# A change to a kernel

A Trainium2 kernel in Tile for eight cores. Each change is traced through the code before it is run; then its result is given, and at the end why.

## The inputs

From the reference program:

~~~python
D_MODEL = 1024
BATCH = 1
SEQ = 1024
DEPTH = 2
MEM_LEN = 256
N_EVEN = (DEPTH + 1) // 2
N_ODD = DEPTH // 2
EPS = 1e-6
A_HEADS = 4
A_WIDTH = D_MODEL // 2
HEAD_DIM = A_WIDTH // A_HEADS
IDX_HEADS = 16
IDX_DIM = 64
TOPK_MAX = 256
Q_BLOCK = 128
ROPE_THETA = 500000.0
POOL_WINDOWS = (2, 4, 8, 16)
B_WIDTH = D_MODEL - A_WIDTH
POOL_GROUP = B_WIDTH // len(POOL_WINDOWS)
AB_SIZES = (A_WIDTH, A_WIDTH, A_WIDTH, B_WIDTH, IDX_HEADS * IDX_DIM, IDX_HEADS, IDX_DIM)
IN_AB = sum(AB_SIZES)
AB_SPLITS = [int(s) for s in np.cumsum(AB_SIZES)[:-1]]
D_CONV = D_MODEL
CONV_WIDTH = 31
C_HEADS = 4
C_HEAD_DIM = D_MODEL // C_HEADS
D_FF = -(-8 * D_MODEL // (3 * 256)) * 256
kernel_name = 'hybrid_dsa_pool_conformer_trunk'
~~~

## The kernel

This version passes the check below.

~~~python
import numpy as np
import concourse.bass as bass
from concourse import mybir
F32 = mybir.dt.float32
BF = mybir.dt.bfloat16
H16 = mybir.dt.float16
AF = mybir.ActivationFunctionType
OP = mybir.AluOpType
AX = mybir.AxisListType
PSUM = bass.MemoryType.PSUM
NEG = -1.0e30
EPS = 1e-6
ROUNDS = 12
D0 = 0.5006
def input_shard_spec():
    c8 = ("core_b", "hbm")
    a8 = ("core_a", "core_b", "hbm")
    return {
        "x": (None, a8, None),
        "cross_wk": ("core_a", None, c8),
        "cross_wv": ("core_a", None, c8),
        "norm_mem": ("core_a", None),
        "cross_q_norm": ("core_a", None),
        "cross_k_norm": ("core_a", None),
        "conv_dw_w": (None, None, a8),
        "conv_dw_b": (None, a8),
        "ffn_w_gate": (None, None, a8),
        "ffn_w_up": (None, None, a8),
        "ffn_w_down": (None, a8, None),
    }
def _tables():
    t = np.arange(1024, dtype=np.float32)
    tab = np.zeros((1024, 128), np.float32)
    def cs(half):
        rot = 2 * half
        inv = (np.float32(500000.0) ** (-np.arange(half, dtype=np.float32) * np.float32(2.0) / np.float32(rot))).astype(np.float32)
        ang = (t[:, None] * inv[None, :]).astype(np.float32)
        return np.cos(ang.astype(np.float64)).astype(np.float32), np.sin(ang.astype(np.float64)).astype(np.float32)
    c, s = cs(16)
    tab[:, 0:16], tab[:, 16:32] = c, s
    c, s = cs(8)
    tab[:, 32:40], tab[:, 40:48] = c, s
    tab[:, 48] = t
    tab[:, 49] = np.where(t < 256, 2.0 ** -11, 3.0e38)
    tab[:, 50] = np.where(t < 128, 0.0, 1.0)
    tab[:, 51:59] = np.arange(8)[None, :]
    i = np.arange(16)
    for g in range(4):
        w = 2 ** (g + 1)
        for r in range(8):
            tab[r * 128:(r + 1) * 128, 64 + g * 16:80 + g * 16] = 1.0 / np.minimum(r * 128 + i + 1, w)
    return tab
def kernel(tc, ins, outs):
    nc = tc.nc
    out = outs[0]
    tab_d = nc.inline_tensor(_tables(), name="pos_tab")
    id_d = nc.inline_tensor(np.eye(128, dtype=np.float32), name="ident_tab")
    kidx_d = nc.inline_tensor(np.arange(1024).astype(np.float32)[None, :], name="kidx_tab")
    from contextlib import ExitStack
    es = ExitStack()
    with es:
        P = lambda name, bufs=1, **k: es.enter_context(tc.tile_pool(name=name, bufs=bufs, **k))
        con = P("con")
        wp = P("wp", 4)
        fwp = P("fw")
        wk2 = P("work", 2)
        sm = P("small", 3)
        per = P("per")
        gp = P("gp", 2)
        ps = P("ps", 3, space=PSUM)
        ps1 = P("ps1", 2, space=PSUM)
        def big(shape, dtype=F32):
            return ps.tile(shape, dtype, name="big", tag="big")
        def one(shape, dtype=F32):
            return ps1.tile(shape, dtype, name="one", tag="one")
        def xst(dtype=F32):
            return wk2.tile([128, 512], dtype, name="xs", tag="xs", bufs=3)
        def small(n, name):
            return sm.tile([128, n], F32, name=name, tag=name)
        x_bf = con.tile([128, 1024], BF, name="x_bf")
        for hf in range(2):
            nc.sync.dma_start(out=x_bf[:, hf * 512:(hf + 1) * 512], in_=ins["x"][0, :, hf * 512:(hf + 1) * 512])
        ident = con.tile([128, 128], F32, name="ident")
        nc.scalar.dma_start(out=ident[:], in_=id_d[:, :])
        def gain(name, l, eng=None):
            t = gp.tile([128, 1024], BF, name="gain", tag="gain")
            (eng or nc.gpsimd).dma_start(out=t[:], in_=ins[name][l, :].partition_broadcast(128))
            return t
        g_mix0 = gain("norm_mix", 0, nc.scalar)
        W = ins["w_in_ab"][0, :, :].rearrange("(k p) n -> p k n", p=128)
        wik = con.tile([128, 8, 80], BF, name="wik")
        nc.sync.dma_start(out=wik[:], in_=W[:, :, 3072:3152])
        pidg = nc.gpsimd.partition_id()
        pids = nc.sync.partition_id()
        pidv = nc.vector.partition_id()
        tab = con.tile([128, 128], F32, name="tab")
        nc.gpsimd.dma_start(out=tab[:], in_=tab_d[bass.ds(pidg * 128, 128), :])
        def rowb(name, ap, n, dtype=BF):
            t = con.tile([128, n], dtype, name=name)
            nc.gpsimd.dma_start(out=t[:], in_=ap.partition_broadcast(128))
            return t
        gk = rowb("gk", ins["a_k_norm"][0, :], 128)
        gq = rowb("gq", ins["a_q_norm"][0, :], 128)
        id_h = con.tile([128, 128], H16, name="id_h")
        id_b = con.tile([128, 128], BF, name="id_b")
        ones_c = con.tile([128, 1], F32, name="ones_c")
        nc.vector.memset(ones_c[:], 1.0)
        mhalf = con.tile([128, 16], F32, name="mhalf")
        nc.vector.memset(mhalf[:], -0.5)
        colrows = con.tile([128, 128], BF, name="colrows")
        nc.vector.memset(colrows[:], 0.0)
        h = con.tile([128, 1024], F32, name="h")
        ik_s = per.tile([128, 256], BF, name="ik_s")
        ik_a = per.tile([128, 8, 256], BF, name="ik_a")
        k_s = per.tile([128, 1024], BF, name="k_s")
        k_a = per.tile([128, 8, 1024], BF, name="k_a")
        v_s = per.tile([128, 512], H16, name="v_s")
        v_a = per.tile([128, 8, 512], H16, name="v_a")
        uh_s = per.tile([128, 64], H16, name="uh_s")
        uh_a = per.tile([128, 8, 64], H16, name="uh_a")
        xgB = per.tile([128, 8, 512], H16, name="xgB")
        yr = per.tile([128, 8, 128], H16, name="yr")
        mk_s = per.tile([128, 1024], BF, name="mk_s")
        mk_a = per.tile([128, 8, 1024], BF, name="mk_a")
        mv_s = per.tile([128, 512], H16, name="mv_s")
        mv_a = per.tile([128, 8, 512], H16, name="mv_a")
        GR = [list(range(8))]
        blk = {}
        def block(n, tiles):
            if "es" in blk:
                blk["es"].close()
            blk["es"] = es.enter_context(ExitStack())
            blk["cc"] = blk["es"].enter_context(tc.collective(replica_groups=GR, shared_outs=[t[:] for t in tiles], sems=n))
            blk["i"] = 0
        def sem():
            blk["i"] += 1
            return blk["cc"], blk["cc"].sems[blk["i"] - 1]
        block(6, (ik_a, k_a, v_a, uh_a, mk_a, mv_a))
        def gather(dst, src):
            cc, s = sem()
            inc = cc.remote_dma_broadcast_einops(dst, src, remote_sem=s, repeat="R p f -> S p R f")
            cc.wait_inc(s, inc, acquire=[dst])
        def a2a(dst, src):
            cc, s = sem()
            inc = cc.remote_dma_broadcast_einops(dst, src, remote_sem=s, rearrange="R P S F -> S P R F")
            cc.wait_inc(s, inc, acquire=[dst])
        def rsq(dst, src, mul, add):
            n = src.shape[1]
            t = sm.tile([128, 16], F32, name="rsq_t", tag="rsq_t")
            nc.vector.tensor_scalar(out=t[:, 0:n], in0=src, scalar1=mul, scalar2=add, op0=OP.mult, op1=OP.add)
            nc.gpsimd.tensor_tensor(out=dst, in0=t[:, 0:n], in1=mhalf[:, 0:n], op=OP.pow)
        def junk(n):
            t = wk2.tile([128, 1024], BF, name="junk", tag="junk", bufs=1)
            return t[:, 0:n]
        def row_rstd(src):
            ss = small(2, "ss")
            for hf in range(2):
                nc.scalar.activation(out=junk(512), in_=src[:, hf * 512:(hf + 1) * 512], func=AF.Square, scale=1.0 / 32.0, accum_out=ss[:, hf:hf + 1])
            t = small(1, "sst")
            nc.vector.tensor_scalar(out=t[:], in0=ss[:, 0:1], scalar1=ss[:, 1:2], scalar2=EPS, op0=OP.add, op1=OP.add)
            r = small(1, "rstd")
            nc.gpsimd.tensor_tensor(out=r[:], in0=t[:], in1=mhalf[:, 0:1], op=OP.pow)
            return r
        def evac(psrc, outs_, sl):
            if "hi" in outs_:
                d = sl(outs_["hi"])
                nc.scalar.copy(out=d, in_=psrc)
                nc.vector.tensor_tensor(out=sl(outs_["lo"]), in0=psrc, in1=d, op=OP.subtract)
            if "h16" in outs_:
                nc.scalar.copy(out=sl(outs_["h16"]), in_=psrc)
        def norm_T(src, gain, outs_, col0=0):
            rstd = row_rstd(src)
            for hf in range(2):
                xs = xst()
                nc.vector.scalar_tensor_tensor(out=xs[:], in0=src[:, hf * 512:(hf + 1) * 512], scalar=rstd[:],
                                               in1=gain[:, hf * 512:(hf + 1) * 512], op0=OP.mult, op1=OP.mult)
                pt = one([128, 4, 128])
                for c in range(4):
                    nc.tensor.transpose(pt[:, c, :], xs[:, c * 128:(c + 1) * 128], ident[:])
                evac(pt[:], outs_, lambda t: t[:, hf * 4:(hf + 1) * 4, col0:col0 + 128])
        def norm_G(src, gain, dsts):
            rstd = row_rstd(src)
            xs_ = wk2.tile([128, 1024], H16, name="p", tag="p")
            xg_ = wk2.tile([128, 8, 128], H16, name="pTs", tag="pTs")
            for hf in range(2):
                xs = xs_[:, hf * 512:(hf + 1) * 512]
                nc.vector.scalar_tensor_tensor(out=xs, in0=src[:, hf * 512:(hf + 1) * 512], scalar=rstd[:],
                                               in1=gain[:, hf * 512:(hf + 1) * 512], op0=OP.mult, op1=OP.mult)
                pt = one([128, 4, 128], H16)
                for c in range(4):
                    nc.tensor.transpose(pt[:, c, :], xs[:, c * 128:(c + 1) * 128], id_h[:])
                xg_s = xg_[:, hf * 4:(hf + 1) * 4, :]
                if hf == 0:
                    nc.scalar.copy(out=xg_s, in_=pt[:])
                else:
                    nc.vector.tensor_copy(out=xg_s, in_=pt[:])
                gather(dsts[hf][:], xg_s.rearrange("p a b -> p (a b)"))
        def wtile():
            return wp.tile([128, 4096], BF, name="w", tag="w")
        e0 = es.enter_context(ExitStack())
        L0 = e0.enter_context(tc.tile_pool(name="L0", bufs=1))
        acc = L0.tile([128, 1024], F32, name="acc")
        iqT = L0.tile([128, 16, 128], BF, name="iqT")
        qhi = L0.tile([128, 4, 128], BF, name="qhi")
        qlo = L0.tile([128, 4, 128], BF, name="qlo")
        abT = L0.tile([128, 8, 128], H16, name="abT")
        rsL = {n: L0.tile([128, 4], F32, name="rs_" + n) for n in "kq"}
        wts = L0.tile([128, 16], F32, name="wts")
        xhi = L0.tile([128, 8, 128], BF, name="xhi")
        xlo = L0.tile([128, 8, 128], BF, name="xlo")
        xe = xgB[:, 2:4, :].rearrange("p a (b c) -> p (a b) c", b=4)
        mb_ = L0.tile([128, 1024], F32, name="mb_")
        s16 = xgB[:, 4:6, :].rearrange("p a b -> p (a b)")
        j16 = xgB[:, 6:8, :].rearrange("p a b -> p (a b)")
        m16 = xgB[:, 0:2, :].rearrange("p a (b c) -> p (a b) c", b=4)
        poT = yr[:, 0:4, :]
        def f4(shape):
            return L0.tile(shape, F32, name="f4", tag="f4", bufs=3)
        def wcols(a, b):
            t = wtile()
            v = t[:].rearrange("p (k n) -> p k n", k=8)
            nc.sync.dma_start(out=v[:, :, 0:b - a], in_=W[:, :, a:b])
            return v
        norm_T(x_bf[:], g_mix0, {"hi": xhi, "lo": xlo})
        def proj(dst, wv, n):
            for si, s in enumerate([xhi, xlo]):
                for k in range(8):
                    nc.tensor.matmul(dst, lhsT=s[:, k, :], rhs=wv[:, k, 0:n], start=(si == 0 and k == 0), stop=(si == 1 and k == 7))
        def rope(x1, x2, half, c0, n, eng):
            cosv = tab[:, c0:c0 + half].unsqueeze(1).to_broadcast([128, n, half])
            sinv = tab[:, c0 + half:c0 + 2 * half].unsqueeze(1).to_broadcast([128, n, half])
            t1, t2, t3, t4 = [wk2.tile([128, n, half], F32, name="rt%d" % i, tag="rt%d" % i, bufs=1) for i in range(4)]
            eng.tensor_tensor(out=t1[:], in0=x1, in1=cosv, op=OP.mult)
            eng.tensor_tensor(out=t2[:], in0=x2, in1=sinv, op=OP.mult)
            eng.tensor_tensor(out=t3[:], in0=x2, in1=cosv, op=OP.mult)
            eng.tensor_tensor(out=t4[:], in0=x1, in1=sinv, op=OP.mult)
            eng.tensor_tensor(out=x1, in0=t1[:], in1=t2[:], op=OP.subtract)
            eng.tensor_tensor(out=x2, in0=t3[:], in1=t4[:], op=OP.add)
        pk = one([128, 80])
        proj(pk[:], wik, 80)
        nc.scalar.mul(out=wts[:], in_=pk[:, 0:16], mul=1.0 / 32.0)
        ikr = wk2.tile([128, 2, 64], F32, name="ikr", tag="ikr", bufs=1)
        nc.vector.tensor_copy(out=ikr[:, 0, :], in_=pk[:, 16:80])
        rope(ikr[:, 0:1, 0:8], ikr[:, 0:1, 8:16], 8, 32, 1, nc.vector)
        nc.vector.tensor_copy(out=ikr[:, 1, :], in_=ikr[:, 0, :])
        pt = one([128, 128])
        nc.tensor.transpose(pt[:], ikr[:].rearrange("p a b -> p (a b)"), ident[:])
        evac(pt[:], {"hi": ik_s, "lo": ik_s[:, 128:256]}, lambda t: t[:, 0:128])
        gather(ik_a[:], ik_s[:])
        def heads(w0, gain, normalize, dst_hi, dst_lo, name):
            wv = wcols(w0, w0 + 512)
            pp = one([128, 512])
            proj(pp[:], wv, 512)
            ssq = small(4, "ssq")
            for hh in range(4):
                nc.scalar.activation(out=junk(128), in_=pp[:, hh * 128:(hh + 1) * 128], func=AF.Square, accum_out=ssq[:, hh:hh + 1])
            rs = rsL[name]
            row = xst()[:].rearrange("p (a b) -> p a b", a=4)
            if normalize:
                rsq(rs[:], ssq[:], 1.0 / 128, EPS)
                for hh in range(4):
                    nc.vector.scalar_tensor_tensor(out=row[:, hh, :], in0=pp[:, hh * 128:(hh + 1) * 128], scalar=rs[:, hh:hh + 1],
                                                   in1=gain[:], op0=OP.mult, op1=OP.mult)
            else:
                rsq(rs[:], ssq[:], 1.0, 128 * EPS)
                nc.vector.tensor_tensor(out=row, in0=pp[:].rearrange("p (a b) -> p a b", a=4),
                                        in1=gain[:].unsqueeze(1).to_broadcast([128, 4, 128]), op=OP.mult)
            rope(row[:, :, 0:16], row[:, :, 16:32], 16, 0, 4, nc.vector)
            pt = one([128, 4, 128])
            for hh in range(4):
                nc.tensor.transpose(pt[:, hh, :], row[:, hh, :], ident[:])
            evac(pt[:], {"hi": dst_hi, "lo": dst_lo}, lambda t: t)
            return rs
        for hf in range(2):
            iq2 = f4([128, 8, 2, 64])
            wv = wcols(2048 + hf * 512, 2560 + hf * 512)
            pp = one([128, 512])
            proj(pp[:], wv, 512)
            pv = pp[:].rearrange("p (a b) -> p a b", a=8)
            nc.scalar.copy(out=iq2[:, :, 0, :], in_=pv)
            nc.vector.tensor_copy(out=iq2[:, :, 1, :], in_=pv)
            v32 = iq2[:].rearrange("p a b c -> p (a b) c")
            rope(v32[:, :, 0:8], v32[:, :, 8:16], 8, 32, 16, nc.vector)
            for g in range(2):
                g8 = hf * 8 + g * 4
                pt = one([128, 4, 128])
                for c in range(4):
                    nc.tensor.transpose(pt[:, c, :], iq2[:, g * 4 + c, :, :].rearrange("p a b -> p (a b)"), ident[:])
                nc.scalar.copy(out=iqT[:, g8:g8 + 4, :], in_=pt[:])
                nc.vector.tensor_tensor(out=iqT[64:128, g8:g8 + 4, :], in0=pt[64:128, :, :], in1=iqT[64:128, g8:g8 + 4, :], op=OP.subtract)
        kidx = f4([128, 1024])
        nc.gpsimd.dma_start(out=kidx[:], in_=kidx_d[0, :].partition_broadcast(128))
        nc.vector.tensor_scalar(out=mb_[:], in0=kidx[:], scalar1=tab[:, 48:49], scalar2=NEG, op0=OP.is_gt, op1=OP.mult)
        heads(512, gk, True, k_s[:, 0:512].rearrange("p (a b) -> p a b", a=4), k_s[:, 512:1024].rearrange("p (a b) -> p a b", a=4), "k")
        gather(k_a[:], k_s[:])
        for hh in range(16):
            pb = big([128, 1024])
            for hf in range(2):
                for lo in range(2):
                    nc.tensor.matmul(pb[:, hf * 512:(hf + 1) * 512], lhsT=iqT[:, hh, :],
                                     rhs=ik_a[:, hf * 4:(hf + 1) * 4, lo * 128:(lo + 1) * 128], start=(lo == 0), stop=(lo == 1))
            r = wk2.tile([128, 1024], F32, name="rel", tag="rel")
            nc.scalar.activation(out=r[:], in_=pb[:], func=AF.Relu)
            if hh == 0:
                nc.vector.tensor_scalar(out=acc[:], in0=r[:], scalar1=wts[:, 0:1], scalar2=None, op0=OP.mult)
            else:
                nc.vector.scalar_tensor_tensor(out=acc[:], in0=r[:], scalar=wts[:, hh:hh + 1], in1=acc[:], op0=OP.mult, op1=OP.add)
        mn = small(1, "mn")
        nc.vector.tensor_reduce(out=mn[:], in_=acc[:], axis=AX.X, op=OP.min)
        mx = small(1, "mx")
        nc.vector.tensor_tensor_reduce(out=acc[:], in0=acc[:], in1=mb_[:], scale=1.0, scalar=-3.0e38, op0=OP.add, op1=OP.max, accum_out=mx[:])
        rng = small(1, "rng")
        nc.vector.tensor_scalar(out=rng[:], in0=mx[:], scalar1=mn[:], scalar2=1.0e-20, op0=OP.subtract, op1=OP.max)
        inv = small(1, "inv")
        nc.vector.reciprocal(out=inv[:], in_=rng[:])
        mni = small(1, "mni")
        nc.vector.scalar_tensor_tensor(out=mni[:], in0=mn[:], scalar=-1.0, in1=inv[:], op0=OP.mult, op1=OP.mult)
        nbi = small(1, "nbi")
        nc.vector.tensor_scalar(out=nbi[:], in0=mni[:], scalar1=2.0 ** -10, scalar2=None, op0=OP.add)
        nc.scalar.activation(out=acc[:], in_=acc[:], func=AF.Relu, scale=inv[:], bias=nbi[:])
        nc.vector.tensor_copy(out=s16, in_=acc[:])
        sN = acc
        tcur = None
        for i in range(ROUNDS):
            cnt = small(1, "cnt")
            nc.vector.tensor_scalar(out=j16, in0=s16, scalar1=(D0 if i == 0 else tcur[:]), scalar2=0.0, op0=OP.is_ge, op1=OP.add, accum_out=cnt[:])
            d = D0 * 2.0 ** -i
            pr = small(1, "pr")
            nc.vector.tensor_scalar(out=pr[:], in0=cnt[:], scalar1=255.5, scalar2=d, op0=OP.is_ge, op1=OP.mult)
            tn = small(1, "tn")
            if i == 0:
                nc.vector.tensor_scalar(out=tn[:], in0=pr[:], scalar1=D0 - d / 2, scalar2=None, op0=OP.add)
            else:
                nc.vector.scalar_tensor_tensor(out=tn[:], in0=pr[:], scalar=-d / 2, in1=tcur[:], op0=OP.add, op1=OP.add)
            tcur = tn
        hi_t = small(1, "hi_t")
        nc.vector.tensor_scalar(out=hi_t[:], in0=tcur[:], scalar1=D0 * 2.0 ** -(ROUNDS - 1) * 0.51, scalar2=None, op0=OP.add)
        chi = small(1, "chi")
        nc.vector.tensor_scalar(out=j16, in0=s16, scalar1=hi_t[:], scalar2=0.0, op0=OP.is_ge, op1=OP.add, accum_out=chi[:])
        yc = wk2.tile([128, 1024], F32, name="rel", tag="rel")
        nc.vector.scalar_tensor_tensor(out=yc[:], in0=s16, scalar=hi_t[:], in1=sN[:], op0=OP.is_lt, op1=OP.mult)
        m8 = small(8, "m8")
        nc.vector.max(out=m8[:], in_=yc[:])
        ix = small(1, "ix")
        nc.vector.tensor_scalar(out=ix[:], in0=chi[:], scalar1=-1.0, scalar2=255.0, op0=OP.mult, op1=OP.add)
        ix2 = small(1, "ix2")
        nc.vector.tensor_scalar(out=ix2[:], in0=ix[:], scalar1=7.0, scalar2=0.0, op0=OP.min, op1=OP.max)
        m8b = small(8, "m8b")
        tau = small(1, "tau")
        nc.vector.scalar_tensor_tensor(out=m8b[:], in0=tab[:, 51:59], scalar=ix2[:], in1=m8[:], op0=OP.is_equal, op1=OP.mult, accum_out=tau[:])
        tau2 = small(1, "tau2")
        nc.vector.tensor_scalar(out=tau2[:], in0=tau[:], scalar1=tab[:, 49:50], scalar2=2.0 ** -11, op0=OP.min, op1=OP.max)
        nc.vector.tensor_scalar(out=mb_[:], in0=sN[:], scalar1=tau2[:], scalar2=NEG, op0=OP.is_lt, op1=OP.mult)
        rq = heads(0, gq, False, qhi[:], qlo[:], "q")
        nc.gpsimd.tensor_tensor(out=xe, in0=xhi[:], in1=xlo[:], op=OP.add)
        nc.gpsimd.tensor_copy(out=id_h[:], in_=ident[:])
        nc.gpsimd.tensor_copy(out=id_b[:], in_=ident[:])
        nc.gpsimd.tensor_copy(out=h[:], in_=x_bf[:])
        wv = wcols(1024, 1536)
        pp = one([128, 512])
        for k in range(8):
            nc.tensor.matmul(pp[:], lhsT=xe[:, k, :], rhs=wv[:, k, :], start=(k == 0), stop=(k == 7))
        nc.scalar.copy(out=v_s[:], in_=pp[:])
        gather(v_a[:], v_s[:])
        wv = wcols(1536, 2048)
        pu = one([128, 4, 128])
        for g in range(4):
            for k in range(8):
                nc.tensor.matmul(pu[:, g, :], lhsT=wv[:, k, g * 128:(g + 1) * 128], rhs=xe[:, k, :], start=(k == 0), stop=(k == 7))
        U = f4([128, 4, 144])
        nc.scalar.copy(out=U[:, :, 16:144], in_=pu[:])
        nc.gpsimd.tensor_copy(out=uh_s[:].rearrange("p (g t) -> p g t", g=4), in_=U[:, :, 128:144])
        gather(uh_a[:], uh_s[:])
        nc.vector.tensor_scalar(out=U[:, :, 0:16], in0=uh_a[:, bass.ds((pidv + 7) % 8, 1), :].rearrange("p a (g t) -> p (a g) t", g=4),
                                scalar1=tab[:, 50:51], scalar2=None, op0=OP.mult)
        nc.gpsimd.dma_start(out=colrows[0:8, :], in_=ins["conv_ln_g"][0, :].rearrange("(c p) -> c p", p=128))
        nc.gpsimd.dma_start(out=colrows[8:16, :], in_=ins["conv_ln_b"][0, :].rearrange("(c p) -> c p", p=128))
        nc.gpsimd.dma_start(out=colrows[16:17, :], in_=ins["conv_b_in"][0:1, bass.ds(pidg * 128, 128)])
        nc.gpsimd.dma_start(out=colrows[17:18, :], in_=ins["conv_b_in"][0:1, bass.ds(pidg * 128 + 1024, 128)])
        nc.gpsimd.dma_start(out=colrows[18:19, :], in_=ins["conv_dw_b"][0:1, :])
        nc.gpsimd.dma_start(out=colrows[19:23, :], in_=ins["pool_scale"][0, :].rearrange("(c p) -> c p", p=128))
        nc.gpsimd.dma_start(out=colrows[32:63, :], in_=ins["conv_dw_w"][0, :, :])
        poolw = con.tile([128, 4, 128], BF, name="poolw")
        nc.gpsimd.dma_start(out=poolw[:], in_=ins["pool_w"][0, :, :, :].rearrange("g c d -> c g d"))
        cgq = rowb("cgq", ins["cross_q_norm"][0, :], 256)
        cgk = rowb("cgk", ins["cross_k_norm"][0, :], 256)
        colp = one([128, 128], BF)
        nc.tensor.transpose(colp[:], colrows[:], id_b[:])
        cols = con.tile([128, 128], F32, name="cols")
        nc.scalar.copy(out=cols[:], in_=colp[:])
        S1 = f4([128, 4, 144])
        S2 = f4([128, 4, 144])
        pe = nc.gpsimd
        pe.tensor_tensor(out=S1[:, :, 1:144], in0=U[:, :, 1:144], in1=U[:, :, 0:143], op=OP.add)
        pe.tensor_tensor(out=S2[:, 1:4, 3:144], in0=S1[:, 1:4, 3:144], in1=S1[:, 1:4, 1:142], op=OP.add)
        pe.tensor_tensor(out=S1[:, 2:4, 7:144], in0=S2[:, 2:4, 7:144], in1=S2[:, 2:4, 3:140], op=OP.add)
        pe.tensor_tensor(out=S2[:, 3:4, 15:144], in0=S1[:, 3:4, 15:144], in1=S1[:, 3:4, 7:136], op=OP.add)
        for g, S in enumerate([S1, S2, S1, S2]):
            pe.tensor_tensor(out=S[:, g, 16:32], in0=S[:, g, 16:32], in1=tab[:, 64 + g * 16:80 + g * 16], op=OP.mult)
            pe.tensor_scalar(out=S[:, g, 32:144], in0=S[:, g, 32:144], scalar1=1.0 / 2 ** (g + 1), scalar2=1.0, op0=OP.mult, op1=OP.mult)
            pe.tensor_tensor(out=poT[:, g, :], in0=S[:, g, 16:144], in1=U[:, g, 16:144], op=OP.subtract)
        py = one([128, 4, 128])
        for g in range(4):
            nc.tensor.matmul(py[:, g, :], lhsT=poolw[:, g, :], rhs=poT[:, g, :], start=True, stop=True)
        for g in range(4):
            nc.scalar.activation(out=abT[:, 4 + g, :], in_=py[:, g, :], func=AF.Copy, scale=cols[:, 19 + g:20 + g])
        g_mem = gain("norm_mem", 0)
        wkv = wtile()
        wkvv = wkv[:].rearrange("p (a k n) -> p a k n", a=2, k=8)
        nc.sync.dma_start(out=wkvv[:, 0, :, :], in_=ins["cross_wk"][0, :, :].rearrange("(k p) n -> p k n", p=128))
        nc.sync.dma_start(out=wkvv[:, 1, :, :], in_=ins["cross_wv"][0, :, :].rearrange("(k p) n -> p k n", p=128))
        gkq = L0.tile([128, 256], F32, name="gkq")
        nc.gpsimd.tensor_tensor(out=gkq[:], in0=cgq[:], in1=cgk[:], op=OP.mult)
        kTh = mk_s[:, 0:512].rearrange("p (d m) -> p d m", d=2)
        kTl = mk_s[:, 512:1024].rearrange("p (d m) -> p d m", d=2)
        for mc in range(2):
            mb = L0.tile([128, 1024], BF, name="mem", tag="mem")
            nc.gpsimd.dma_start(out=mb[:], in_=ins["mem"][0, mc * 128:(mc + 1) * 128, :])
            mhi = L0.tile([128, 8, 128], BF, name="mhi", tag="mhi")
            mlo = L0.tile([128, 8, 128], BF, name="mlo", tag="mlo")
            norm_T(mb[:], g_mem, {"hi": mhi, "lo": mlo, "h16": m16})
            pk = one([128, 256])
            for si, s in enumerate([mhi, mlo]):
                for k in range(8):
                    nc.tensor.matmul(pk[:], lhsT=s[:, k, :], rhs=wkvv[:, 0, k, :], start=(si == 0 and k == 0), stop=(si == 1 and k == 7))
            ssm = small(1, "ssm")
            nc.scalar.activation(out=junk(256), in_=pk[:], func=AF.Square, accum_out=ssm[:])
            rk = small(1, "rk")
            rsq(rk[:], ssm[:], 1.0 / 256, EPS)
            kk = xst()
            nc.vector.scalar_tensor_tensor(out=kk[:, 0:256], in0=pk[:], scalar=rk[:], in1=gkq[:], op0=OP.mult, op1=OP.mult)
            pt = one([128, 2, 128])
            for d in range(2):
                nc.tensor.transpose(pt[:, d, :], kk[:, d * 128:(d + 1) * 128], ident[:])
            evac(pt[:], {"hi": kTh, "lo": kTl}, lambda t: t[:, :, mc * 128:(mc + 1) * 128])
            pv = one([128, 256])
            for k in range(8):
                nc.tensor.matmul(pv[:], lhsT=m16[:, k, :], rhs=wkvv[:, 1, k, :], start=(k == 0), stop=(k == 7))
            nc.scalar.copy(out=mv_s[:, mc * 256:(mc + 1) * 256], in_=pv[:])
        gather(mk_a[:], mk_s[:])
        gather(mv_a[:], mv_s[:])
        for hh in range(4):
            pb = big([128, 1024])
            for hf in range(2):
                trip = [(qhi, 0), (qlo, 0), (qhi, 512)]
                for i, (qq, o) in enumerate(trip):
                    nc.tensor.matmul(pb[:, hf * 512:(hf + 1) * 512], lhsT=qq[:, hh, :],
                                     rhs=k_a[:, hf * 4:(hf + 1) * 4, o + hh * 128:o + (hh + 1) * 128], start=(i == 0), stop=(i == 2))
            lm = wk2.tile([128, 1024], F32, name="rel", tag="rel")
            mxh = small(1, "mxh")
            nc.vector.tensor_tensor_reduce(out=lm[:], in0=pb[:], in1=mb_[:], scale=1.0, scalar=-3.0e38, op0=OP.add, op1=OP.max, accum_out=mxh[:])
            nb = small(1, "nb")
            nc.vector.scalar_tensor_tensor(out=nb[:], in0=mxh[:], scalar=-1.0, in1=rq[:, hh:hh + 1], op0=OP.mult, op1=OP.mult)
            p = wk2.tile([128, 1024], H16, name="p", tag="p")
            s = small(1, "s")
            nc.scalar.activation(out=p[:], in_=lm[:], func=AF.Exp, bias=nb[:], scale=rq[:, hh:hh + 1], accum_out=s[:])
            ri = small(1, "ri")
            nc.vector.reciprocal(out=ri[:], in_=s[:])
            dg = wk2.tile([128, 128], H16, name="dg", tag="dg")
            nc.vector.tensor_scalar(out=dg[:], in0=id_h[:], scalar1=ri[:], scalar2=None, op0=OP.mult)
            pT = big([128, 8, 128])
            for c in range(8):
                nc.tensor.matmul(pT[:, c, :], lhsT=p[:, c * 128:(c + 1) * 128], rhs=dg[:], start=True, stop=True)
            pTs = wk2.tile([128, 8, 128], H16, name="pTs", tag="pTs")
            nc.scalar.copy(out=pTs[:, 0:4, :], in_=pT[:, 0:4, :])
            nc.vector.tensor_copy(out=pTs[:, 4:8, :], in_=pT[:, 4:8, :])
            pa = one([128, 128])
            for c in range(8):
                nc.tensor.matmul(pa[:], lhsT=v_a[:, c, hh * 128:(hh + 1) * 128], rhs=pTs[:, c, :], start=(c == 0), stop=(c == 7))
            nc.scalar.copy(out=abT[:, hh, :], in_=pa[:])
        def out_proj(srcT, wdram):
            acc_ = big([128, 1024])
            wr = wdram.rearrange("(k p) n -> p k n", p=128)
            for q in range(2):
                wt = wtile()
                wv_ = wt[:].rearrange("p (k n) -> p k n", k=4)
                nc.sync.dma_start(out=wv_, in_=wr[:, q * 4:(q + 1) * 4, :])
                for k in range(4):
                    for nh in range(2):
                        nc.tensor.matmul(acc_[:, nh * 512:(nh + 1) * 512], lhsT=srcT[:, q * 4 + k, :], rhs=wv_[:, k, nh * 512:(nh + 1) * 512],
                                         start=(q == 0 and k == 0), stop=(q == 1 and k == 3))
            for nh in range(2):
                nc.vector.tensor_tensor(out=h[:, nh * 512:(nh + 1) * 512], in0=acc_[:, nh * 512:(nh + 1) * 512], in1=h[:, nh * 512:(nh + 1) * 512], op=OP.add)
        block(16, (k_a, v_a, xgB, yr, mk_a))
        out_proj(abT, ins["w_out_ab"][0, :, :])
        e0.close()
        act = P("act", reuse_waits="tile")
        xT = act.tile([128, 8, 128], H16, name="xT")
        hiT = act.tile([128, 8, 128], BF, name="hiT")
        loT = act.tile([128, 8, 128], BF, name="loT")
        hd = act.tile([128, 3, 1024], BF, name="hd")
        qTh = hd[:, 0, :].rearrange("p (a b) -> p a b", a=8)
        qTl = hd[:, 1, :].rearrange("p (a b) -> p a b", a=8)
        dgw = act.tile([128, 31, 128], H16, name="dgw")
        z = act.tile([128, 1056], H16, name="z")
        cvT = xT
        PIECES = [(0, 512), (512, 256), (768, 256)]
        sos = [act.tile([128, 8, f], BF, name="so%d" % i) for i, (_, f) in enumerate(PIECES)]
        k_f = k_a[:].rearrange("p a b -> p (a b)")
        mk_f = mk_a[:].rearrange("p a b -> p (a b)")
        def piece(flat, c0, f):
            return flat[:, c0 * 8:(c0 + f) * 8].rearrange("p (r f) -> p r f", r=8)
        nc.vector.memset(z[:, 0:30], 0.0)
        for j in range(31):
            (nc.gpsimd if j % 3 == 0 else nc.vector).tensor_scalar(out=dgw[:, j, :], in0=id_h[:], scalar1=cols[:, 32 + j:33 + j], scalar2=1.0, op0=OP.mult, op1=OP.mult)
        def cross(l):
            norm_T(h[:], gain("norm_cross", l), {"hi": hiT, "lo": loT})
            pq = big([128, 8, 128])
            wr = ins["cross_wq"][l, :, :].rearrange("(k p) n -> p k n", p=128)
            wts_ = []
            for q in range(2):
                wt = wtile()
                wv_ = wt[:].rearrange("p (k n) -> p k n", k=4)
                nc.sync.dma_start(out=wv_, in_=wr[:, q * 4:(q + 1) * 4, :])
                wts_.append(wv_)
            sq = wk2.tile([128, 8, 128], F32, name="rel", tag="rel")
            for c in range(8):
                for k in range(8):
                    for si, s in enumerate([hiT, loT]):
                        nc.tensor.matmul(pq[:, c, :], lhsT=wts_[k // 4][:, k % 4, c * 128:(c + 1) * 128], rhs=s[:, k, :],
                                         start=(k == 0 and si == 0), stop=(k == 7 and si == 1))
                if c % 4 == 3:
                    sl = slice(c - 3, c + 1)
                    nc.scalar.copy(out=qTh[:, sl, :], in_=pq[:, sl, :])
                    nc.vector.tensor_tensor(out=qTl[:, sl, :], in0=pq[:, sl, :], in1=qTh[:, sl, :], op=OP.subtract)
                    nc.scalar.activation(out=sq[:, sl, :], in_=pq[:, sl, :], func=AF.Square)
            pss = one([128, 4])
            for hh in range(4):
                for d in range(2):
                    nc.tensor.matmul(pss[:, hh:hh + 1], lhsT=sq[:, hh * 2 + d, :], rhs=ones_c[:], start=(d == 0), stop=(d == 1))
            rs = small(4, "rsx")
            rsq(rs[:], pss[:], 1.0, 256 * EPS)
            pl = big([128, 4, 256])
            for hh in range(4):
                sl = l * 4 + hh
                ops = [(d, qq, o) for d in range(2) for qq, o in ((qTh, 0), (qTl, 0), (qTh, 512))]
                for i, (d, qq, o) in enumerate(ops):
                    nc.tensor.matmul(pl[:, hh, :], lhsT=qq[:, hh * 2 + d, :], rhs=mk_a[:, sl, o + d * 256:o + (d + 1) * 256], start=(i == 0), stop=(i == 5))
            mxx = small(4, "mxx")
            nb = small(4, "nbx")
            p = wk2.tile([128, 4, 256], H16, name="p", tag="p")
            s = small(4, "sx")
            ri = small(4, "rix")
            pT = big([128, 8, 128])
            pTs = wk2.tile([128, 8, 128], H16, name="pTs", tag="pTs")
            po = big([128, 8, 128])
            for b in range(2):
                hs = slice(b * 2, b * 2 + 2)
                nc.vector.tensor_reduce(out=mxx[:, hs], in_=pl[:, hs, :], axis=AX.X, op=OP.max)
                nc.vector.scalar_tensor_tensor(out=nb[:, hs], in0=mxx[:, hs], scalar=-1.0, in1=rs[:, hs], op0=OP.mult, op1=OP.mult)
                for hh in range(b * 2, b * 2 + 2):
                    nc.scalar.activation(out=p[:, hh, :], in_=pl[:, hh, :], func=AF.Exp, bias=nb[:, hh:hh + 1], scale=rs[:, hh:hh + 1], accum_out=s[:, hh:hh + 1])
                nc.vector.reciprocal(out=ri[:, hs], in_=s[:, hs])
                for hh in range(b * 2, b * 2 + 2):
                    dg = wk2.tile([128, 128], H16, name="dg", tag="dg")
                    nc.vector.tensor_scalar(out=dg[:], in0=id_h[:], scalar1=ri[:, hh:hh + 1], scalar2=None, op0=OP.mult)
                    for m in range(2):
                        nc.tensor.matmul(pT[:, hh * 2 + m, :], lhsT=p[:, hh, m * 128:(m + 1) * 128], rhs=dg[:], start=True, stop=True)
                bs = slice(b * 4, b * 4 + 4)
                nc.scalar.copy(out=pTs[:, bs, :], in_=pT[:, bs, :])
                for hh in range(b * 2, b * 2 + 2):
                    for d in range(2):
                        for m in range(2):
                            nc.tensor.matmul(po[:, hh * 2 + d, :], lhsT=mv_a[:, l * 4 + hh, m * 256 + d * 128:m * 256 + (d + 1) * 128], rhs=pTs[:, hh * 2 + m, :], start=(m == 0), stop=(m == 1))
                nc.vector.tensor_copy(out=xT[:, bs, :], in_=po[:, bs, :])
            out_proj(xT, ins["cross_wo"][l, :, :])
        def xg(k, t):
            src = v_a if k < 4 else xgB
            return src[:, t * 4:(t + 1) * 4, (k % 4) * 128:(k % 4 + 1) * 128]
        def ffn(l):
            fg = fwp.tile([128, 8, 352], BF, name="fg", tag="fg")
            nc.sync.dma_start(out=fg[:], in_=ins["ffn_w_gate"][l, :, :].rearrange("(k p) n -> p k n", p=128))
            fu = fwp.tile([128, 8, 352], BF, name="fu", tag="fu")
            nc.sync.dma_start(out=fu[:], in_=ins["ffn_w_up"][l, :, :].rearrange("(k p) n -> p k n", p=128))
            fd = fwp.tile([128, 3, 1024], BF, name="fd", tag="fd")
            nc.sync.dma_start(out=fd[:, 0:2, :], in_=ins["ffn_w_down"][l, 0:256, :].rearrange("(f p) n -> p f n", p=128))
            nc.sync.dma_start(out=fd[0:96, 2, :], in_=ins["ffn_w_down"][l, 256:352, :])
            norm_G(h[:], gain("norm_ffn", l), (v_a, xgB))
            for c in range(3):
                m = 128 if c < 2 else 96
                pgs = [big([128, 2, 512]) for _ in range(2)]
                for kh in range(2):
                    for t in range(2):
                        for gi, wt in enumerate((fg, fu)):
                            for k in range(kh * 4, kh * 4 + 4):
                                nc.tensor.matmul(pgs[t][0:m, gi, :], lhsT=wt[:, k, c * 128:c * 128 + m], rhs=xg(k, t), start=(k == 0), stop=(k == 7))
                for t in range(2):
                    sg = xst()
                    nc.scalar.activation(out=sg[0:m, :], in_=pgs[t][0:m, 0, :], func=AF.Silu)
                    nc.vector.tensor_tensor(out=hd[0:m, c, t * 512:(t + 1) * 512], in0=pgs[t][0:m, 1, :], in1=sg[0:m, :], op=OP.mult)
            for i, (c0, f) in enumerate(PIECES):
                so = sos[i]
                for r2 in range(4):
                    pd = big([128, 2, 512])
                    for a in range(2):
                        for c in range(3):
                            m = 128 if c < 2 else 96
                            nc.tensor.matmul(pd[:, a, 0:f], lhsT=hd[0:m, c, (r2 * 2 + a) * 128:(r2 * 2 + a + 1) * 128], rhs=fd[0:m, c, c0:c0 + f],
                                             start=(c == 0), stop=(c == 2))
                    if r2 % 2 == 0:
                        nc.scalar.copy(out=so[:, r2 * 2:r2 * 2 + 2, :], in_=pd[:, :, 0:f])
                    else:
                        nc.vector.tensor_copy(out=so[:, r2 * 2:r2 * 2 + 2, :], in_=pd[:, :, 0:f])
                a2a(piece(k_f, c0, f), so[:])
            for i, (c0, f) in enumerate(PIECES):
                rv = piece(k_f, c0, f)
                pr = one([128, 512])
                for r in range(8):
                    nc.tensor.matmul(pr[:, 0:f], lhsT=id_b[:], rhs=rv[:, r, :], start=(r == 0), stop=(r == 7))
                if l == 0:
                    nc.vector.tensor_tensor(out=h[:, c0:c0 + f], in0=pr[:, 0:f], in1=h[:, c0:c0 + f], op=OP.add)
                else:
                    o_s = hiT[:].rearrange("p a b -> p (a b)")[:, c0:c0 + f]
                    nc.vector.tensor_tensor(out=o_s, in0=pr[:, 0:f], in1=h[:, c0:c0 + f], op=OP.add)
                    o_a = piece(mk_f, c0, f)
                    gather(o_a, o_s)
                    nc.sync.dma_start(out=out[0, :, c0:c0 + f].rearrange("(r p) f -> p r f", r=8), in_=o_a)
        cross(0)
        ffn(0)
        wc_r = ins["conv_w_in"][0, :, :].rearrange("(k p) n -> p k n", p=128)
        cwin = wtile()[:, 0:2048].rearrange("p (k a n) -> p k a n", k=8, a=2)
        for i in range(2):
            nc.sync.dma_start(out=cwin[:, :, i, :], in_=wc_r[:, :, bass.ds(pids * 128 + i * 1024, 128)])
        norm_G(h[:], gain("norm_mix", 1), (v_a, xgB))
        pgs = [big([128, 2, 512]) for _ in range(2)]
        for kh in range(2):
            for t in range(2):
                for gi in (1, 0):
                    for k in range(kh * 4, kh * 4 + 4):
                        nc.tensor.matmul(pgs[t][:, gi, :], lhsT=cwin[:, k, gi, :], rhs=xg(k, t), start=(k == 0), stop=(k == 7))
        for t in range(2):
            sg = xst()
            nc.scalar.activation(out=sg[:], in_=pgs[t][:, 1, :], func=AF.Sigmoid, bias=cols[:, 17:18])
            nc.vector.scalar_tensor_tensor(out=z[:, 30 + t * 512:30 + (t + 1) * 512], in0=pgs[t][:, 0, :], scalar=cols[:, 16:17], in1=sg[:], op0=OP.add, op1=OP.mult)
        py = big([128, 2, 512])
        ys = wk2.tile([128, 8, 128], H16, name="pTs", tag="pTs")
        for t in range(2):
            for j in range(31):
                nc.tensor.matmul(py[:, t, :], lhsT=dgw[:, j, :], rhs=z[:, t * 512 + j:t * 512 + j + 512], start=(j == 0), stop=(j == 30))
            nc.vector.tensor_scalar(out=ys[:, t * 4:(t + 1) * 4, :].rearrange("p a b -> p (a b)"), in0=py[:, t, :], scalar1=cols[:, 18:19], scalar2=None, op0=OP.add)
        a2a(yr[:], ys[:])
        pt16 = one([128, 1024], H16)
        for c in range(8):
            nc.tensor.transpose(pt16[:, c * 128:(c + 1) * 128], yr[:, c, :], id_h[:])
        st = act.tile([128, 2, 6], F32, name="st")
        yt = wk2.tile([128, 1024], F32, name="rel", tag="rel")
        for i in range(2):
            nc.scalar.copy(out=yt[:, i * 512:(i + 1) * 512], in_=pt16[:, i * 512:(i + 1) * 512])
            nc.vector.bn_stats(out=st[:, i, :], in_=yt[:, i * 512:(i + 1) * 512])
        mv = act.tile([128, 2], F32, name="mv")
        nc.vector.bn_aggr(out=mv[:], in_=st[:])
        rl = small(1, "rl")
        rsq(rl[:], mv[:, 1:2], 1.0, EPS)
        xs = wk2.tile([128, 1024], H16, name="p", tag="p")
        pt2 = one([128, 8, 128], H16)
        for hf in range(2):
            nc.vector.tensor_scalar(out=xs[:, hf * 512:(hf + 1) * 512], in0=yt[:, hf * 512:(hf + 1) * 512], scalar1=mv[:, 0:1], scalar2=rl[:], op0=OP.subtract, op1=OP.mult)
            for c in range(hf * 4, hf * 4 + 4):
                nc.tensor.transpose(pt2[:, c, :], xs[:, c * 128:(c + 1) * 128], id_h[:])
            for c in range(hf * 4, hf * 4 + 4):
                nc.scalar.activation(out=cvT[:, c, :], in_=pt2[:, c, :], func=AF.Silu, scale=cols[:, c:c + 1], bias=cols[:, 8 + c:9 + c])
        out_proj(cvT, ins["conv_w_out"][0, :, :])
        cross(1)
        ffn(1)
~~~

## The check

Each version is built for the chip and then run in the instruction-level simulator with its race detector on. The run must end, and the outputs must be finite and agree with the reference within bounds. A version can fail by a data race, a semaphore race, a deadlock, NaN or inf, wrong values, a read of memory that it has not written, or a refusal by the build. The simulator fills memory that was never written with NaN and refuses most reads of bytes that still belong to an earlier tile. Tile gives a tile its slot at its first write; tiles of one tag take their slots in the order in which the code first writes them, while other ready work may be reordered; a deadlock over slots is found when the kernel is built.

## Change 1, to the kernel above

~~~diff
--- before.py
+++ after.py
@@ -95,9 +95,9 @@
         pidv = nc.vector.partition_id()
         tab = con.tile([128, 128], F32, name="tab")
         nc.gpsimd.dma_start(out=tab[:], in_=tab_d[bass.ds(pidg * 128, 128), :])
-        def rowb(name, ap, n, dtype=BF):
+        def rowb(name, ap, n, dtype=BF, eng=None):
             t = con.tile([128, n], dtype, name=name)
-            nc.gpsimd.dma_start(out=t[:], in_=ap.partition_broadcast(128))
+            (eng or nc.gpsimd).dma_start(out=t[:], in_=ap.partition_broadcast(128))
             return t
         gk = rowb("gk", ins["a_k_norm"][0, :], 128)
         gq = rowb("gq", ins["a_q_norm"][0, :], 128)
@@ -108,7 +108,6 @@
         mhalf = con.tile([128, 16], F32, name="mhalf")
         nc.vector.memset(mhalf[:], -0.5)
         colrows = con.tile([128, 128], BF, name="colrows")
-        nc.vector.memset(colrows[:], 0.0)
         h = con.tile([128, 1024], F32, name="h")
         ik_s = per.tile([128, 256], BF, name="ik_s")
         ik_a = per.tile([128, 8, 256], BF, name="ik_a")
@@ -291,6 +290,27 @@
         kidx = f4([128, 1024])
         nc.gpsimd.dma_start(out=kidx[:], in_=kidx_d[0, :].partition_broadcast(128))
         nc.vector.tensor_scalar(out=mb_[:], in0=kidx[:], scalar1=tab[:, 48:49], scalar2=NEG, op0=OP.is_gt, op1=OP.mult)
+        mems = []
+        for mc in range(2):
+            mb = L0.tile([128, 1024], BF, name="mem%d" % mc)
+            nc.vector.tensor_copy(out=mb[:, 0:1], in_=ik_s[:, 0:1])
+            nc.sync.dma_start(out=mb[:], in_=ins["mem"][0, mc * 128:(mc + 1) * 128, :])
+            mems.append(mb)
+        g_mem = gp.tile([128, 1024], BF, name="gain", tag="gain")
+        nc.vector.tensor_copy(out=g_mem[:, 0:1], in_=ik_s[:, 0:1])
+        nc.sync.dma_start(out=g_mem[:], in_=ins["norm_mem"][0, :].partition_broadcast(128))
+        nc.vector.tensor_scalar(out=colrows[:], in0=ik_s[:, 0:128], scalar1=3.0e38, scalar2=None, op0=OP.is_gt)
+        nc.sync.dma_start(out=colrows[0:8, :], in_=ins["conv_ln_g"][0, :].rearrange("(c p) -> c p", p=128))
+        nc.sync.dma_start(out=colrows[8:16, :], in_=ins["conv_ln_b"][0, :].rearrange("(c p) -> c p", p=128))
+        nc.sync.dma_start(out=colrows[16:17, :], in_=ins["conv_b_in"][0:1, bass.ds(pids * 128, 128)])
+        nc.sync.dma_start(out=colrows[17:18, :], in_=ins["conv_b_in"][0:1, bass.ds(pids * 128 + 1024, 128)])
+        nc.sync.dma_start(out=colrows[18:19, :], in_=ins["conv_dw_b"][0:1, :])
+        nc.sync.dma_start(out=colrows[19:23, :], in_=ins["pool_scale"][0, :].rearrange("(c p) -> c p", p=128))
+        nc.sync.dma_start(out=colrows[32:63, :], in_=ins["conv_dw_w"][0, :, :])
+        poolw = con.tile([128, 4, 128], BF, name="poolw")
+        nc.sync.dma_start(out=poolw[:], in_=ins["pool_w"][0, :, :, :].rearrange("g c d -> c g d"))
+        cgq = rowb("cgq", ins["cross_q_norm"][0, :], 256, eng=nc.sync)
+        cgk = rowb("cgk", ins["cross_k_norm"][0, :], 256, eng=nc.sync)
         heads(512, gk, True, k_s[:, 0:512].rearrange("p (a b) -> p a b", a=4), k_s[:, 512:1024].rearrange("p (a b) -> p a b", a=4), "k")
         gather(k_a[:], k_s[:])
         for hh in range(16):
@@ -317,9 +337,9 @@
         nc.vector.scalar_tensor_tensor(out=mni[:], in0=mn[:], scalar=-1.0, in1=inv[:], op0=OP.mult, op1=OP.mult)
         nbi = small(1, "nbi")
         nc.vector.tensor_scalar(out=nbi[:], in0=mni[:], scalar1=2.0 ** -10, scalar2=None, op0=OP.add)
-        nc.scalar.activation(out=acc[:], in_=acc[:], func=AF.Relu, scale=inv[:], bias=nbi[:])
-        nc.vector.tensor_copy(out=s16, in_=acc[:])
-        sN = acc
+        nc.vector.tensor_scalar(out=s16, in0=acc[:], scalar1=inv[:], scalar2=nbi[:], op0=OP.mult, op1=OP.add)
+        sN = f4([128, 1024])
+        nc.scalar.activation(out=sN[:], in_=acc[:], func=AF.Relu, scale=inv[:], bias=nbi[:])
         tcur = None
         for i in range(ROUNDS):
             cnt = small(1, "cnt")
@@ -353,9 +373,9 @@
         nc.vector.tensor_scalar(out=mb_[:], in0=sN[:], scalar1=tau2[:], scalar2=NEG, op0=OP.is_lt, op1=OP.mult)
         rq = heads(0, gq, False, qhi[:], qlo[:], "q")
         nc.gpsimd.tensor_tensor(out=xe, in0=xhi[:], in1=xlo[:], op=OP.add)
-        nc.gpsimd.tensor_copy(out=id_h[:], in_=ident[:])
-        nc.gpsimd.tensor_copy(out=id_b[:], in_=ident[:])
-        nc.gpsimd.tensor_copy(out=h[:], in_=x_bf[:])
+        nc.scalar.copy(out=id_h[:], in_=ident[:])
+        nc.scalar.copy(out=id_b[:], in_=ident[:])
+        nc.scalar.copy(out=h[:], in_=x_bf[:])
         wv = wcols(1024, 1536)
         pp = one([128, 512])
         for k in range(8):
@@ -373,17 +393,6 @@
         gather(uh_a[:], uh_s[:])
         nc.vector.tensor_scalar(out=U[:, :, 0:16], in0=uh_a[:, bass.ds((pidv + 7) % 8, 1), :].rearrange("p a (g t) -> p (a g) t", g=4),
                                 scalar1=tab[:, 50:51], scalar2=None, op0=OP.mult)
-        nc.gpsimd.dma_start(out=colrows[0:8, :], in_=ins["conv_ln_g"][0, :].rearrange("(c p) -> c p", p=128))
-        nc.gpsimd.dma_start(out=colrows[8:16, :], in_=ins["conv_ln_b"][0, :].rearrange("(c p) -> c p", p=128))
-        nc.gpsimd.dma_start(out=colrows[16:17, :], in_=ins["conv_b_in"][0:1, bass.ds(pidg * 128, 128)])
-        nc.gpsimd.dma_start(out=colrows[17:18, :], in_=ins["conv_b_in"][0:1, bass.ds(pidg * 128 + 1024, 128)])
-        nc.gpsimd.dma_start(out=colrows[18:19, :], in_=ins["conv_dw_b"][0:1, :])
-        nc.gpsimd.dma_start(out=colrows[19:23, :], in_=ins["pool_scale"][0, :].rearrange("(c p) -> c p", p=128))
-        nc.gpsimd.dma_start(out=colrows[32:63, :], in_=ins["conv_dw_w"][0, :, :])
-        poolw = con.tile([128, 4, 128], BF, name="poolw")
-        nc.gpsimd.dma_start(out=poolw[:], in_=ins["pool_w"][0, :, :, :].rearrange("g c d -> c g d"))
-        cgq = rowb("cgq", ins["cross_q_norm"][0, :], 256)
-        cgk = rowb("cgk", ins["cross_k_norm"][0, :], 256)
         colp = one([128, 128], BF)
         nc.tensor.transpose(colp[:], colrows[:], id_b[:])
         cols = con.tile([128, 128], F32, name="cols")
@@ -404,7 +413,6 @@
             nc.tensor.matmul(py[:, g, :], lhsT=poolw[:, g, :], rhs=poT[:, g, :], start=True, stop=True)
         for g in range(4):
             nc.scalar.activation(out=abT[:, 4 + g, :], in_=py[:, g, :], func=AF.Copy, scale=cols[:, 19 + g:20 + g])
-        g_mem = gain("norm_mem", 0)
         wkv = wtile()
         wkvv = wkv[:].rearrange("p (a k n) -> p a k n", a=2, k=8)
         nc.sync.dma_start(out=wkvv[:, 0, :, :], in_=ins["cross_wk"][0, :, :].rearrange("(k p) n -> p k n", p=128))
@@ -414,8 +422,7 @@
         kTh = mk_s[:, 0:512].rearrange("p (d m) -> p d m", d=2)
         kTl = mk_s[:, 512:1024].rearrange("p (d m) -> p d m", d=2)
         for mc in range(2):
-            mb = L0.tile([128, 1024], BF, name="mem", tag="mem")
-            nc.gpsimd.dma_start(out=mb[:], in_=ins["mem"][0, mc * 128:(mc + 1) * 128, :])
+            mb = mems[mc]
             mhi = L0.tile([128, 8, 128], BF, name="mhi", tag="mhi")
             mlo = L0.tile([128, 8, 128], BF, name="mlo", tag="mlo")
             norm_T(mb[:], g_mem, {"hi": mhi, "lo": mlo, "h16": m16})
@@ -439,13 +446,15 @@
             nc.scalar.copy(out=mv_s[:, mc * 256:(mc + 1) * 256], in_=pv[:])
         gather(mk_a[:], mk_s[:])
         gather(mv_a[:], mv_s[:])
-        for hh in range(4):
+        def logits(hh):
             pb = big([128, 1024])
             for hf in range(2):
                 trip = [(qhi, 0), (qlo, 0), (qhi, 512)]
                 for i, (qq, o) in enumerate(trip):
                     nc.tensor.matmul(pb[:, hf * 512:(hf + 1) * 512], lhsT=qq[:, hh, :],
                                      rhs=k_a[:, hf * 4:(hf + 1) * 4, o + hh * 128:o + (hh + 1) * 128], start=(i == 0), stop=(i == 2))
+            return pb
+        def softmax(hh, pb):
             lm = wk2.tile([128, 1024], F32, name="rel", tag="rel")
             mxh = small(1, "mxh")
             nc.vector.tensor_tensor_reduce(out=lm[:], in0=pb[:], in1=mb_[:], scale=1.0, scalar=-3.0e38, op0=OP.add, op1=OP.max, accum_out=mxh[:])
@@ -454,20 +463,34 @@
             p = wk2.tile([128, 1024], H16, name="p", tag="p")
             s = small(1, "s")
             nc.scalar.activation(out=p[:], in_=lm[:], func=AF.Exp, bias=nb[:], scale=rq[:, hh:hh + 1], accum_out=s[:])
+            return p, s
+        def weighted(hh, p, s):
             ri = small(1, "ri")
             nc.vector.reciprocal(out=ri[:], in_=s[:])
             dg = wk2.tile([128, 128], H16, name="dg", tag="dg")
             nc.vector.tensor_scalar(out=dg[:], in0=id_h[:], scalar1=ri[:], scalar2=None, op0=OP.mult)
-            pT = big([128, 8, 128])
-            for c in range(8):
-                nc.tensor.matmul(pT[:, c, :], lhsT=p[:, c * 128:(c + 1) * 128], rhs=dg[:], start=True, stop=True)
             pTs = wk2.tile([128, 8, 128], H16, name="pTs", tag="pTs")
-            nc.scalar.copy(out=pTs[:, 0:4, :], in_=pT[:, 0:4, :])
-            nc.vector.tensor_copy(out=pTs[:, 4:8, :], in_=pT[:, 4:8, :])
+            for b in range(2):
+                pT = one([128, 4, 128])
+                for c in range(4):
+                    nc.tensor.matmul(pT[:, c, :], lhsT=p[:, (b * 4 + c) * 128:(b * 4 + c + 1) * 128], rhs=dg[:], start=True, stop=True)
+                if b == 0:
+                    nc.scalar.copy(out=pTs[:, 0:4, :], in_=pT[:])
+                else:
+                    nc.vector.tensor_copy(out=pTs[:, 4:8, :], in_=pT[:])
             pa = one([128, 128])
             for c in range(8):
                 nc.tensor.matmul(pa[:], lhsT=v_a[:, c, hh * 128:(hh + 1) * 128], rhs=pTs[:, c, :], start=(c == 0), stop=(c == 7))
             nc.scalar.copy(out=abT[:, hh, :], in_=pa[:])
+            return s
+        pbs = [logits(hh) for hh in range(3)]
+        sm_ = [softmax(0, pbs[0])]
+        for hh in range(4):
+            if hh == 0:
+                pbs.append(logits(3))
+            if hh < 3:
+                sm_.append(softmax(hh + 1, pbs[hh + 1]))
+            s = weighted(hh, *sm_[hh])
         def out_proj(srcT, wdram):
             acc_ = big([128, 1024])
             wr = wdram.rearrange("(k p) n -> p k n", p=128)
@@ -484,6 +507,7 @@
         block(16, (k_a, v_a, xgB, yr, mk_a))
         out_proj(abT, ins["w_out_ab"][0, :, :])
         e0.close()
+        late = s
         act = P("act", reuse_waits="tile")
         xT = act.tile([128, 8, 128], H16, name="xT")
         hiT = act.tile([128, 8, 128], BF, name="hiT")
@@ -569,10 +593,13 @@
             return src[:, t * 4:(t + 1) * 4, (k % 4) * 128:(k % 4 + 1) * 128]
         def ffn(l):
             fg = fwp.tile([128, 8, 352], BF, name="fg", tag="fg")
+            fu = fwp.tile([128, 8, 352], BF, name="fu", tag="fu")
+            fd = fwp.tile([128, 3, 1024], BF, name="fd", tag="fd")
+            if l == 0:
+                for t in (fg, fu, fd):
+                    nc.vector.tensor_copy(out=t[:, 0, 0:1], in_=late[:])
             nc.sync.dma_start(out=fg[:], in_=ins["ffn_w_gate"][l, :, :].rearrange("(k p) n -> p k n", p=128))
-            fu = fwp.tile([128, 8, 352], BF, name="fu", tag="fu")
             nc.sync.dma_start(out=fu[:], in_=ins["ffn_w_up"][l, :, :].rearrange("(k p) n -> p k n", p=128))
-            fd = fwp.tile([128, 3, 1024], BF, name="fd", tag="fd")
             nc.sync.dma_start(out=fd[:, 0:2, :], in_=ins["ffn_w_down"][l, 0:256, :].rearrange("(f p) n -> p f n", p=128))
             nc.sync.dma_start(out=fd[0:96, 2, :], in_=ins["ffn_w_down"][l, 256:352, :])
             norm_G(h[:], gain("norm_ffn", l), (v_a, xgB))
~~~

### Trace

1. The diff in order.
 - `rowb` gains an `eng` argument.
 - The `colrows` memset goes.
 - Before `heads(512, ...)`: `mem0`, `mem1`, `g_mem`, `colrows`, `poolw`, `cgq`, `cgk` are loaded on `nc.sync`; the first four are first touched by a vector write that reads `ik_s`.
 - `s16` now comes directly from `acc` on the vector engine; `sN` becomes a new tile of tag `f4`.
 - `id_h`, `id_b`, `h` are copied on the scalar engine.
 - The old gpsimd loads and the old `g_mem` and `mem` tile go.
 - The attention loop is split into `logits`, `softmax`, `weighted`; `pT` moves from `big` to two `one` tiles.
 - `late = s`; in `ffn(0)`, `fg`, `fu`, `fd` get a one-column vector write before their DMAs.

2. New sync loads. Would HWDGE have to cast? The Trainium skill's DMA page ties casts to GpSimd. Already on sync or scalar: `x` into `x_bf` (BF), `norm_mix` into a BF `gain` tile, `W` into BF tiles, and BF `o_a` out to `out`. These DRAM tensors are therefore bf16. The dtypes of `mem`, `norm_mem` and the convolution rows are not printed, though the pattern points to bf16. The offset registers match the engine: `bass.ds(pids * 128, 128)` uses the sync `pids`. No illegal operand shows.

3. Is every byte of `colrows` written before the transpose? `tensor_scalar(out=colrows[:], in0=ik_s[:, 0:128], scalar1=3.0e38, ..., op0=OP.is_gt)` covers 128 × 128. Columns 0:128 of `ik_s` come from `evac` with `"hi": ik_s`, and finite values give 0.0. The row DMAs then overwrite rows 0-22 and 32-62; these are ordinary tile WAW dependencies. `nc.tensor.transpose(colp[:], colrows[:], id_b[:])` follows in code. Closed.

4. Seed writes. `mb[:, 0:1]` and `g_mem[:, 0:1]` are overwritten by full-width DMAs, ordered as WAW on one tile. `ik_s` is only read, alongside the gather's read. The sync DMAs wait for `ik_s`, which needs only earlier loads (`wik`, `x_bf`), so no cycle forms. The `gain` tag has two slots: `g_mix0`, `g_mem`, then cross gain in slot 0 after `norm_T(x_bf...)`. Closed.

5. Space, in bytes per partition.
 - `con` 12384, `wp` 32768, `fw` 17408, `work` 27648 (xs 6144, junk 2048, rt 2048, ikr 512, rel 8192, p 4096, pTs 4096, dg 512).
 - `small`: 33 tags of 32 plus one of 64, times 3, is 3360.
 - `per` 71296, `gp` 4096. Running total 168960.
 - `L0`: acc 4096, iqT 4096, qhi and qlo 2048, abT 2048, rs 64, wts 64, xhi and xlo 4096, mb_ 4096, f4 12288, gkq 1024, mems 4096, mhi and mlo 4096, giving 42112.
 - Total 211072, against about 212,800. It fits with about 1,700 to spare. `act` is about 38816, below `L0`.

6. Slots of `f4` (3). First writes: iq2, iq2, kidx, `sN`, `U`, `S1`, `S2`. `sN`, `U` and `S1` take the slots of the two iq2 tiles and kidx, and `S2` takes `sN`'s. The last read of `sN` is the `is_lt` line writing `mb_`, which depends on nothing in the pooling. No deadlock.

7. The new `s16`: `tensor_scalar(out=s16, in0=acc[:], scalar1=inv[:], scalar2=nbi[:], op0=OP.mult, op1=OP.add)`. What does it write for masked keys? `mb_` is `NEG` = -1e30 where `kidx` exceeds the row's position, and `tensor_tensor_reduce` adds it into `acc`. On core 0, row 0, keys 1 to 1023 hold about -1e30; a middle row such as t = 512 has 511 such keys; only row 1023 has none. `inv` is 1/(mx - mn), where both are ordinary score values, so the product stays about -1e30 over the score range. The destination `s16` is a view of `xgB`, which is `H16`, whose largest finite magnitude is 65504. Bringing -1e30·inv inside that needs a score range above about 1.5e25, which normalised activations do not give. The converted value therefore overflows to -inf if conversion follows IEEE. The Trainium skill does not say that the vector output saturates.

8. What did the old code do there? It ran `activation(out=acc[:], ..., func=AF.Relu, ...)` in place first, so a masked key was 0 before `tensor_copy(out=s16, in_=acc[:])`. The clamp now runs only into `sN`, so nothing clamps the path into `s16`. Unmasked keys stay finite: (acc - mn)·inv + 2^-10 lies between 2^-10 and about 1.001.

9. Do later results go wrong from it? `is_ge` on -inf gives 0, as it did for 0. `yc` is `(s16 < hi_t) * sN`, that is 1 × 0 = 0. Counts, `tau` and the mask stay the same. The infinity does not reach the output through these lines; it stands in an intermediate tile, written on nearly every row of every core.

10. Scalar-engine copies of `id_h`, `id_b`, `h`: SBUF to SBUF, exact for 0 and 1 and for bf16 to fp32. Readers `colp` and `dg` come later. Closed.

11. Attention pipeline. `big` has 3 slots of two banks: logits 0, 1, 2 fill them. `softmax(0)` reads `pbs[0]` before `logits(3)` first writes, and that read is the tile's only reader. `p` has 2 slots: p0, p1; `weighted(0)` precedes `softmax(2)` in code and releases p0. Tag `s` has 3 slots: s0, s1, s2, then s3 in s0's slot after `weighted(0)` read it. `one` has two slots: pT b = 0, pT b = 1, then `pa` waits only for the scalar copy of b = 0. PSUM is 3 × 2 + 2 × 1 = 8 banks. Closed.

12. Each `pT` matmul writes its own 128 columns with `start=True, stop=True`, so a later clear of bits in the bank loses no partial sum. `pa` accumulates alone in its bank.

13. `late`: `weighted(3)` returns s3, `[128, 1]` fp32 in pool `small`, with no later allocation of tag `s`. The copies `t[:, 0, 0:1]` are legal, and the weight DMAs overwrite column 0 on all partitions: `fd[:, 0:2, :]` covers `fd`'s. In `ffn(1)` each tile is first written by its DMA. Closed.

14. Weighing. Space, slots, banks, seeds and queues close. What remains is step 7: an fp16 overflow to -inf at the masked keys, produced on every schedule. The comparisons absorb it, so it fails only if the check watches values on the way, or the conversion does not saturate. The listed failures name NaN or inf generally, and the kernel otherwise uses finite sentinels (-1e30, 3.0e38). The forecast is a non-finite intermediate at the `s16` write, with a pass as the main alternative if infinities confined to comparisons are tolerated.

Verdict before the run: it produces NaN or inf (chance of passing: 42 in 100).

### Result

The version produced NaN or inf.

~~~text
concourse.bass_interp.WorkerFailure: Worker process crashed during simulation: 1 (exit code 1), 2 (exit code 1), 3 (exit code 1), 4 (exit code 1), 5 (exit code 1), 6 (exit code 1), 7 (exit code 1), 8 (exit code 1)
Worker 1 raised bass_rust.NonfiniteError: xgB_158 has 122816 nonfinite elements, 93.701171875%
(The other workers' errors are in this exception's `raised`, and on stderr.)
~~~

## Trying a fix

Step 7 found this fault. Worker 1's 122816 elements of xgB are core 0's masked keys in s16: 131072 − 8256, and 93.701171875% of that view. The s16 write needs its zero clamp; a Relu straight from acc supplies it and keeps sN separate.

~~~diff
--- before.py
+++ after.py
@@ -338,5 +338,5 @@
         nbi = small(1, "nbi")
         nc.vector.tensor_scalar(out=nbi[:], in0=mni[:], scalar1=2.0 ** -10, scalar2=None, op0=OP.add)
-        nc.vector.tensor_scalar(out=s16, in0=acc[:], scalar1=inv[:], scalar2=nbi[:], op0=OP.mult, op1=OP.add)
+        nc.scalar.activation(out=s16, in_=acc[:], func=AF.Relu, scale=inv[:], bias=nbi[:])
         sN = f4([128, 1024])
         nc.scalar.activation(out=sN[:], in_=acc[:], func=AF.Relu, scale=inv[:], bias=nbi[:])
~~~

Relu turns every masked value into 0 before it reaches H16, and unmasked values stay near 2^-10 to 1.001. Both activations compute the same affine from an unchanged acc, so s16 is again the rounded sN. No tile, slot or byte is added. The remaining risk is a fault hidden until now in the later part of the change, such as the sync loads' dtypes, the tight SBUF total or the reordered attention; those traced clean, so a pass is likely. Chance of passing: 87 in 100.

The patched version passed the check.

The pass bears out the cause: the clamp before the `H16` store cures the fault, though the patched version was not run on a chip. It gives up one part of the change, the write of `s16` on the vector engine; the separate `sN` and everything else stay. Copying `s16` from `sN` after its Relu would also store clamped values.

## Why change 1 failed

The rule here, that the non-finite values in `xgB` end the run, comes from the message. Before the change, the in-place `AF.Relu` on `acc` protected the fp16 copy.

On a chip only the checker objects, as far as the code shows: the thresholds are positive, so `is_ge` gives 0 for -inf as for 0, and `is_lt` gives 1 times an `sN` of 0 (not run).

The trace in hindsight. The forecast was right. Steps 7 and 8 decided it, and both hold. Two steps are loosely put: step 4's list of the loads behind `ik_s` leaves out `g_mix0`, `ident` and `tab`, which are also loaded earlier, and step 14's "or" should be "and", since the failure needs both a store that does not saturate and a check on intermediate values. The failing run settles both doubts: the simulated store does not saturate, and the run stops at a non-finite intermediate tile. Step 2 rested on unprinted input dtypes; the patched version passed with the same sync loads, so they are accepted. Step 5's 211072 bytes, about 1,700 under the limit, did not change with the patch, and the build took them.

To carry over. When a change removes a clamp between a sentinel mask such as -1e30 and a store to fp16, check that every masked value still fits the narrower type, even if later comparisons would absorb an infinity.
